# A change to a kernel

A Trainium2 kernel in raw Bass. Each change is traced through the code before it is run; then its result is given, and at the end why.

## The inputs

From the reference program:

~~~python
D_MODEL = 1024
BATCH = 1
SEQ = 256
DEPTH = 2
DEC_BATCH = 8
DEC_SEQ = 4
PAST_LEN = 2048
PAGE_SIZE = 128
N_MIXERS = 2
N_MLSTM_LAYERS = (DEPTH + 1) // 2
N_CMLP_LAYERS = DEPTH // 2
MLSTM_PROJ = 2
MLSTM_INNER = MLSTM_PROJ * D_MODEL
MLSTM_HEADS = 4
MLSTM_HEAD_DIM = MLSTM_INNER // MLSTM_HEADS
QKV_BLOCK = 4
N_QKV_BLOCKS = MLSTM_INNER // QKV_BLOCK
CONV_WIDTH = 4
MLSTM_CHUNK = 64
STAB_INIT = -1e30
CMLP_CHUNK = 128
CMLP_HIDDEN = 4 * D_MODEL
CMLP_HALF = CMLP_HIDDEN // 2
CMLP_GROUPS = 8
CMLP_GROUP_DIM = CMLP_HALF // CMLP_GROUPS
MOE_GROUPS = 4
MOE_EXPERTS_PER_GROUP = 8
MOE_TOP_GROUPS = 1
MOE_TOP_K = 2
MOE_HIDDEN = 512
kernel_name = 'mlstm_gmlp_hier_moe_decoder_step'
~~~

The reference program's inputs, by name, type and shape:

~~~text
x_prompt: float32 [1, 256, 1024]
x_sample: float32 [8, 4, 1024]
state_mlstm_C: float32 [1, 8, 4, 512, 512]
state_mlstm_n: float32 [1, 8, 4, 512]
state_mlstm_m: float32 [1, 8, 4]
state_mlstm_conv: float32 [1, 8, 3, 2048]
norm_mix: float32 [2, 1024]
norm_ffn: float32 [2, 1024]
norm_final: float32 [1024]
mlstm_w_up: float32 [1, 1024, 4096]
mlstm_conv_w: float32 [1, 4, 2048]
mlstm_conv_b: float32 [1, 2048]
mlstm_w_q: float32 [1, 512, 4, 4]
mlstm_w_k: float32 [1, 512, 4, 4]
mlstm_w_v: float32 [1, 512, 4, 4]
mlstm_w_ig: float32 [1, 6144, 4]
mlstm_b_ig: float32 [1, 4]
mlstm_w_fg: float32 [1, 6144, 4]
mlstm_b_fg: float32 [1, 4]
mlstm_skip: float32 [1, 2048]
mlstm_hn_w: float32 [1, 4, 512]
mlstm_w_down: float32 [1, 2048, 1024]
cmlp_w_in: float32 [1, 1024, 4096]
cmlp_b_in: float32 [1, 4096]
cmlp_ln_w: float32 [1, 2048]
cmlp_ln_b: float32 [1, 2048]
cmlp_w_s: float32 [1, 8, 128, 128]
cmlp_b_s: float32 [1, 8, 128]
cmlp_w_out: float32 [1, 2048, 1024]
cmlp_b_out: float32 [1, 1024]
moe_w_rg: float32 [2, 1024, 4]
moe_b_rg: float32 [2, 4]
moe_w_re: float32 [2, 4, 1024, 8]
moe_b_re: float32 [2, 4, 8]
moe_w_gate: float32 [2, 4, 8, 1024, 512]
moe_w_up: float32 [2, 4, 8, 1024, 512]
moe_w_down: float32 [2, 4, 8, 512, 1024]
~~~

## The kernel

This version passes the check below. Parts that the changes do not touch are left out, as marked.

~~~python
from contextlib import ExitStack
import concourse.bass as bass
from concourse import mybir
F32 = mybir.dt.float32
BF16 = mybir.dt.bfloat16
I32 = mybir.dt.int32
ALU = mybir.AluOpType
ACT = mybir.ActivationFunctionType
AX = mybir.AxisListType
P = 128
D = 1024
KD = D // P
NPROMPT = 256
NB = 8
SB = 4
NS = NB * SB
NT = NPROMPT + NS
TOK = [(0, 128), (128, 128), (256, NS)]
INNER = 2048
KI = INNER // P
H = 4
DH = INNER // H
MH = DH // P
XE = 3 + NPROMPT + NB * 7
XS = 3 + NPROMPT
KSCALE = DH ** -0.5
# ... lines 27 to 46 left out
PAGE = 4096
RING = 6
NEG = -1.0e30
ZLAG = 3
UPD = (5, 6, 1, 2)
# ... lines 52 to 58 stand in the diff
def build(nc, A, O):
    with ExitStack() as ctx:
# ... lines 61 to 63 left out
        def s(name):
            if name not in sems:
                sems[name] = ctx.enter_context(nc.semaphore("s_" + name))
            return sems[name]
        def at(t, off, *dims):
            n = 1
            for d in dims:
                n *= d
            v = t[:, off:off + n]
            if len(dims) == 1:
                return v
            if len(dims) == 2:
                return v.rearrange("p (a b) -> p a b", b=dims[1])
            return v.rearrange("p (a b c) -> p a b c", b=dims[1], c=dims[2])
        B = [ctx.enter_context(nc.psum_tensor(f"bank{i}", [P, 512], F32)) for i in range(8)]
        xT = sb("xT", [P, KD, NT])
        hT = sb("hT", [P, KD, NT])
        ident = sb("ident", [P, P])
# ... lines 82 to 85 left out
        bmask = sb("bmask", [P, 32])
        vecs = sb("vecs", [P, 192])
        wr = sb("wr", [P, 2, KD, 36])
        rbias = sb("rbias", [P, 2, 36])
        rows = sb("rows", [P, NT])
        small = sb("small", [P, 64])
# ... lines 92 to 96 left out
        gfold = small[:, 50:58]
# ... lines 98 to 102 left out
        arena = sb("arena", [P, HIGH + 2 * NT])
# ... lines 104 to 106 left out
        after = ring0 + RING * PAGE
# ... lines 108 to 110 left out
        wif = at(arena, 14256, 48, 8)
        nT = at(arena, 14640, MH, 32)
        catA = arena[0:4, 14768:14768 + NT + 8 + NS]
        tm = at(arena, 15096, 3, 12)
# ... lines 115 to 118 left out
        m0 = arena[0:4, 15296:15296 + NB]
        gb = arena[0:4, 15304:15306]
        nst = arena[0:1, 15306:15306 + DH]
        nrow = arena[0:NB, after + 4608:after + 4608 + 2 * DH].rearrange("p (i d) -> p i d", i=2)
        gfinal = arena[:, ring0:ring0 + D]
# ... lines 124 to 131 stand in the diff
        raw_re = at(arena, 12720, 1024)
        raw_rg = at(arena, 13744, 512)
        raw_if = at(arena, after, 2, 512)
        raw_qkv = at(arena, after + 1024, 512)
        raw_vec = at(arena, after + 1536, 2, P)
# ... lines 137 to 146 stand in the diff
        cvout = at(high, 1024, DH)
        vtoks = [at(arena, after + 5632, 2, DH), at(high, 6144, 3, DH)]
        wks = [at(arena, after + 6656, 3, DH), at(high, 7680, 3, DH)]
        vts = [arena[0:NS, 15872:15872 + DH], vtoks[1][0:NS, 2, :]]
        gt = at(high, 6144, 10, NT)
# ... lines 152 to 154 left out
        cv27 = at(high, 9216, KI, 27)
        qz = at(high, 10048, MH, NT)
        fw = at(arena, after + 5632, 48, 8)
# ... lines 158 to 163 stand in the diff
        iota32 = rows[:, 128:160]
        thr8 = rows[:, 160:168]
        place0 = rows[:, 168:170]
# ... lines 167 to 202 left out
        V = {}
# ... lines 204 to 221 left out
        def landed(eng, key, j):
            slot, n = place[key, j]
            eng.wait_ge(s(f"page_landed{slot}"), n)
# ... lines 225 to 234 left out
        def values_of(h, j):
            return vtoks[h % 2][:, j, :] if j < 2 else vts[h % 2]
        def turn_of_spread(h, n):
# ... lines 238 to 243 stand in the diff
        @block.sync
        def _(sp):
# ... lines 246 to 261 left out
            def load_rows(name, n):
                c0 = V[name]
# ... lines 264 to 387 left out
        def _(pool):
            chain = [0]
            def link(ins):
                chain[0] += 1
                ins.then_inc(s("pool_chain"), 1)
                pool.wait_ge(s("pool_chain"), chain[0])
# ... lines 394 to 396 left out
            pool.memset(onesb[:], 1.0).then_inc(s("consts"), 1)
            link(pool.memset(ident[:], 0.0))
            keep(ident[:], [[-1, P]], 0, 1, 1.0, ALU.not_equal).then_inc(s("consts"), 1)
            pool.memset(ones[:], 1.0).then_inc(s("consts"), 1)
            link(pool.memset(bmask[:], 1.0))
            link(keep(bmask[:], [[-4, 32]], 0, 1))
            keep(bmask[:], [[4, 32]], 3, -1).then_inc(s("consts"), 1)
            link(pool.memset(beforeb[:], 1.0))
            keep(beforeb[:], [[1, P]], -1, -1).then_inc(s("consts"), 1)
            pool.memset(xe[:, :, 0:3], 0.0).then_inc(s("consts"), 1)
            link(pool.memset(small[:], 0.0))
            link(pool.memset(eps6, 1e-6))
            pool.memset(eps5, 1e-5).then_inc(s("consts"), 1)
            pool.memset(rows[:], 0.0).then_inc(s("consts"), 1)
            pool.memset(gt[0:96, 0, :], 0.0).then_inc(s("consts"), 1)
            pool.wait_ge(s("consts"), 4)
# ... lines 413 to 426 stand in the diff
            for h in range(2):
                pool.dma_start(nrow[:, h, :], n_in[h]).then_inc(s(f"n_landed{h}"), 16)
            pool.wait_ge(s("cv_out"), 1)
            for k in range(4):
# ... lines 431 to 437 stand in the diff
                           allow_slow_non_contiguous=True).then_inc(s("m_stored"), 16)
            for h in range(H):
# ... lines 440 to 444 left out
                keep(es, [[-SB, NB], [0, SB]], 0, 1).then_inc(s("e_masked"), 1)
# ... lines 446 to 453 left out
            pool.wait_ge(s("gates_pe"), 2)
# ... lines 455 to 468 left out
        def _(act):
            def norm(n):
                act.wait_ge(s("ss"), n // 2)
                act.activation(stdv, B[7][:, 0:NT], ACT.Sqrt, bias=eps6, scale=1.0 / D).then_inc(s("std"), 1)
            act.wait_ge(s("consts"), 7)
# ... lines 474 to 478 left out
            act.activation(xstd, xss, ACT.Sqrt, bias=eps6, scale=1.0 / D).then_inc(s("std"), 1)
            def silu(c):
                act.wait_ge(s("conv"), c + 1)
                act.activation(xc[:, c, 0:NPROMPT], ctmp[:, c % 2, 0:NPROMPT], ACT.Silu).then_inc(s("xc"), 1)
# ... lines 483 to 492 stand in the diff
                act.activation(sample_view(xe[:, m, :])[:, :, 3:7],
                               B[m % 4][:, NPROMPT:NT].rearrange("p (b s) -> p b s", s=SB),
                               ACT.Copy).then_inc(s("xm_out"), 1)
# ... lines 496 to 523 stand in the diff
                j = ORDER[i]
# ... lines 525 to 540 stand in the diff
                act.activation(ibc[:, h, :], B[0][:, NT + 8:NT + 8 + NS], ACT.Exp).then_inc(s("bc_exp"), 1)
            def weights(h):
                if h > 0:
                    act.wait_ge(s("stw"), 3 * h)
                    act.wait_ge(s("num_mm"), 3 * h - 2)
                act.activation(ew[:, 0:256], B[0][:, 0:256], ACT.Exp, scale=-1.0, bias=tm[:, 0, h:h + 1]) \
                    .then_inc(s("e_ready"), 1)
                act.activation(ew[:, 256:384], B[0][:, 128:256], ACT.Exp, scale=-1.0, bias=tm[:, 1, h:h + 1]) \
                    .then_inc(s("e_ready"), 1)
                act.activation(ew[0:NS, 384:416], B[0][0:NS, 256:288], ACT.Exp, scale=-1.0,
                               bias=tm[0:NS, 2, h:h + 1]).then_inc(s("e_ready"), 1)
            def key_out(h, i):
                j = ORDER[i]
                n = TOK[j][1]
                act.wait_ge(s("k_mm"), 3 * h + i + 1)
                act.activation(wks[h % 2][0:n, j, :], B[KEYS[h > 0][i]][0:n, :], ACT.Copy, scale=tm[0:n, j, 8 + h:9 + h]) \
                    .then_inc(s("wk"), 1)
            def spread_out(h, n):
# ... lines 559 to 561 left out
                act.activation((wk8, v8)[n % 2][:, n // 2, :], B[SPREAD[h > 0][n]][:, :], ACT.Copy).then_inc(s("spread_out"), 1)
            def prompt_state_out(h, i):
# ... lines 564 to 567 left out
                act.activation(cst[:, i % 2, :], B[state_bank(h, i)][:, :], ACT.Copy).then_inc(s("cp_out"), 1)
# ... lines 569 to 571 left out
            def prompt_normaliser_out(h):
# ... lines 573 to 575 left out
                act.activation(nst[:].rearrange("o (p i) -> o p i", i=MH), B[3][0:1, :].rearrange("o (i p) -> o p i", i=MH), ACT.Copy).then_inc(s("np_out"), 1)
                act.wait_ge(s("np_out"), h + 1)
                act.dma_start(O["n_p"][0, :, h, :], nst[:]).then_inc(s("np_stored"), 16)
# ... lines 579 to 596 stand in the diff
            weights(0)
            for h in range(H):
                more = h + 1 < H
# ... lines 600 to 694 left out
            for m in range(2 * KI):
                act.wait_ge(s("in_scaled"), m + 1)
                dst = vT[:, m, :] if m < KI else uT[:, m - KI, :]
                act.activation(dst, scaled[:, m % 2, :], ACT.Gelu_apprx_tanh,
                               bias=vec("cmlp_b_in", (m + KI) % (2 * KI))).then_inc(s("gelu"), 1)
# ... lines 700 to 718 left out
        def _(pe):
            mm, tr = pe.matmul, pe.transpose
            def sum_squares(n, k):
                pe.wait_ge(s("sq"), KD * (n - 1) + k + 1)
                ins = mm(B[7][:, 0:NT], ones[:], (hT, sqx)[n == 2][:, k, :], start=(k == 0), stop=(k == KD - 1),
                         skip_group_check=True)
# ... lines 725 to 800 left out
            def router_behind(L):
                def tile(k):
                    if k == 0:
                        pe.wait_ge(s("raw_out"), 6)
                    pe.wait_ge(s("sq"), KD * (2 * L) + k + 1)
                    mm(B[7][0:36, 0:NT], wr[:, L, k, :], xT[:, k, :], start=(k == 0), stop=(k == KD - 1),
                       skip_group_check=True)
                    ins = mm(B[7][64:P, 0:NT], ones[:, 0:64], hT[:, k, :], start=(k == 0), stop=(k == KD - 1),
                             skip_group_check=True)
                    if k == KD - 1:
                        ins.then_inc(s("logits_mm"), 1)
                def after(m):
# ... lines 813 to 816 left out
                return after
# ... lines 818 to 829 stand in the diff
                mm(B[6][32:40, 0:NPROMPT], fw[:, 32 + m, :], xe[:, m, 3:XS], start=(m == 0), stop=(m == KI - 1),
                   skip_group_check=True)
                mm(B[6][64:72, NPROMPT:NT], fw[:, 32 + m, :], xms[:, m, :], start=(m == 0), stop=(m == KI - 1),
                   skip_group_check=True).then_inc(s("gate_part"), 1)
            def behind_up(m):
                if m == 0:
                    small_weights()
                elif m == 2:
                    folded_gates()
                elif m > 2:
# ... lines 840 to 872 stand in the diff
                for c in range(MH):
                    m = MH * h + c
                    lhs = xe[:, m, 3 + t0:3 + t0 + t] if j < 2 else xms[:, m, :]
                    ins = mm(B[VALUES[h > 0][i]][0:t, 128 * c:128 * c + 128], lhs, bd[:, 2, m, :], start=True, stop=True)
# ... lines 877 to 889 stand in the diff
                mm(B[0][:, 0:NT + 8 + NS], ident[0:4, h:h + 1].to_broadcast([4, P]), catA[:, :],
                   start=True, stop=True).then_inc(s("bc_mm"), 1)
            def keys_by_token(h, i):
# ... lines 893 to 899 stand in the diff
                    pe.wait_ge(s("pieces"), 2 * h + turn_of_spread(h, n))
# ... lines 901 to 929 left out
            def between(h, b):
# ... lines 931 to 947 left out
                elif b == 1 and more:
# ... lines 949 to 951 left out
                    keys_by_token(h + 1, 1)
                elif b == 2:
# ... lines 954 to 977 stand in the diff
                    v0, v1 = values_of(h, 0), values_of(h, 1)
# ... lines 979 to 987 left out
                elif b == 7:
# ... lines 989 to 1001 left out
                    else:
# ... lines 1003 to 1005 left out
                        pe.wait_ge(s("np_out"), h + 1)
# ... lines 1007 to 1044 stand in the diff
                    for i in range(MH):
                        mm(B[4][NS * i:NS * i + NS, :], qz[:, i, NS * b:NS * b + NS], cview(q)[:, i, :],
                           start=(b == 0), stop=(b == NB - 1), skip_group_check=True)
# ... lines 1048 to 1057 left out
            pe.wait_ge(s("np_out"), H)
# ... lines 1059 to 1081 left out
            def moe(L, base):
# ... lines 1083 to 1086 left out
                for n in range(6):
                    c, j = divmod(n, 3)
                    t0, t = TOK[j]
# ... lines 1090 to 1132 left out
                def outputs(q, turn, h, j):
# ... lines 1134 to 1137 left out
                    for f in range(MF):
                        for c in range(2):
                            for e in range(2):
                                r = (64 * (j ^ c)) + CAP * e
                                ins = mm(B[4 + c][r:r + CAP, :], hxT[:, j, 64 * f + CAP * e:64 * f + CAP * e + CAP],
                                         w[e][:, f, 512 * c:512 * c + 512], start=(f == 0), stop=(f == MF - 1),
                                         skip_group_check=True)
# ... lines 1145 to 1245 left out
            def final_rows(m, j):
                t0, t = TOK[j]
# ... lines 1248 to 1258 left out
        def _(dve):
            chain = [0]
            def link(ins):
                chain[0] += 1
                ins.then_inc(s("dve_chain"), 1)
                dve.wait_ge(s("dve_chain"), chain[0])
            tt, ts, stt, copy = dve.tensor_tensor, dve.tensor_scalar, dve.scalar_tensor_tensor, dve.tensor_copy
            def raw_copies(n, copies):
                dve.wait_ge(s("raw_tr"), n)
                for dst, src in copies:
                    ins = copy(dst, src)
                ins.then_inc(s("raw_out"), 1)
            dve.wait_ge(s("consts"), 2)
# ... lines 1272 to 1274 left out
            for k in range(KD):
                dve.wait_ge(s("x_tr"), k + 1)
                copy(xT[:, k, :], B[k % 2][:, 0:NT]).then_inc(s("xT"), 1)
# ... lines 1278 to 1281 left out
            dve.wait_ge(s("raw_out"), 1)
            dve.wait_ge(s("xT"), KD)
# ... lines 1284 to 1290 stand in the diff
                            B[5][:, :].rearrange("p (e r k) -> p r k e", e=8, r=8)[:, 4 * i + g, :, :])
                           for i in range(2) for g in range(G)])
            dve.wait_ge(s("consts"), 6)
# ... lines 1294 to 1296 left out
            dve.wait_ge(s("raw_out"), 5)
            wrk = wr[:].rearrange("p i k e -> p (i k) e")
            tt(wrk, wrk, vecs[:, V["norm_ffn"]:V["norm_ffn"] + 2 * KD].unsqueeze(2).to_broadcast([P, 2 * KD, 36]),
               ALU.mult).then_inc(s("raw_out"), 1)
            dve.wait_ge(s("consts"), 7)
            dve.tensor_reduce(gfold, ident[:, 0:96].rearrange("p (g c) -> p c g", g=3)[:, 0:8, :], AX.X, ALU.add) \
                .then_inc(s("masks"), 1)
            def fold_gates():
                dve.wait_ge(s("raw_tr"), 6)
                r = [B[4 + i][:, 0:384].rearrange("p (t n) -> p t n", n=8) for i in range(4)]
                w = [wqkv[:, i, :].unsqueeze(2).to_broadcast([P, 48, 8]) for i in range(4)]
                link(tt(fw, r[0], w[0], ALU.mult))
                for i in range(1, 4):
# ... lines 1310 to 1315 stand in the diff
                    token = ident[0:NS, 16 * half:16 * half + 16].rearrange("p (b s) -> p b s", b=4).unsqueeze(2)
                    for a in range(2):
                        to = spread[:, half, a, :].rearrange("p (b c s) -> p b c s", b=4, c=8)
                        for piece, places in enumerate(PIECES[a]):
# ... lines 1320 to 1331 stand in the diff
                y = ctmp[:, m % 2, 0:W]
                link(ts(y, xe[:, m, 0:W], vec("mlstm_conv_w", m), vec("mlstm_conv_b", m), ALU.mult, ALU.add))
                for i in range(1, 4):
                    ins = stt(y, xe[:, m, i:i + W], vec("mlstm_conv_w", KI * i + m), y, ALU.mult, ALU.add)
# ... lines 1336 to 1402 stand in the diff
                ins.then_inc(s("qz"), 1)
            def scores_and_normaliser(h):
# ... lines 1405 to 1416 left out
            def denominators(h):
                dve.wait_ge(s("num_mm"), 3 * h + 1)
                for j, (_, n) in enumerate(TOK):
                    ts(dden[0:n, j:j + 1], B[3][0:n, j:j + 1], -1.0, None, ALU.mult).then_inc(s("dden"), 1)
# ... lines 1421 to 1438 left out
            def head_statistics(h, j):
# ... lines 1440 to 1443 left out
                link(dve.bn_aggr(headmv[0:n, c, :], lnst[0:n]))
# ... lines 1445 to 1451 stand in the diff
            for h in range(H):
                for b in range(NB):
                    for i in range(MH):
# ... lines 1455 to 1457 left out
                        stt(c, c, decb[:, h, b:b + 1], B[UPD[n % 4]][:, :], ALU.mult, ALU.add).then_inc(s("c_new"), 1)
# ... lines 1459 to 1734 left out
def sample_view_all(xe, first=0):
    return xe[:, :, XS:XE].rearrange("p m (b x) -> p m b x", x=7)[:, :, :, first:first + 3]
# ... lines 1737 to 1750 left out
    arrays, ins, outs = {}, {}, {}
# ... lines 1752 to 1754 left out
        ins[name] = nc.dram_tensor(f"in_{name}", a.shape, _mybir.dt.from_np(a.dtype), kind="ExternalInput").ap()
# ... lines 1756 to 1760 left out
~~~

## The check

Each version is built for the chip and then run in the instruction-level simulator with its race detector on. The run must end, and the outputs must be finite and agree with the reference within bounds. A version can fail by a data race, a semaphore race, a deadlock, NaN or inf, wrong values, a read of memory that it has not written, or a refusal by the build. The simulator fills memory that was never written with NaN and refuses most reads of bytes that still belong to an earlier tile.

## Change 1, to the kernel above

~~~diff
--- before.py
+++ after.py
@@ -52,7 +52,9 @@
 PIECES = ((slice(0, 3), slice(3, 6), slice(6, 8)), (slice(0, 8, 3), slice(1, 8, 3), slice(2, 8, 3)))
 ORDER = (2, 0, 1)
 KEYS = ((5, 6, 4), (3, 0, 3))
-VALUES = ((5, 6, 3), (0, 7, 3))
+VALUES = ((6, 4, 3), (0, 7, 3))
+Q_DVE = (4, 5, 6, 7, 8)
+Q_ACT = tuple(m for m in range(KI) if m not in Q_DVE)
 SPREAD = ((3, 1, 3, 0), (3, 7, 3, 0))
 STATE = (7, 0, 7, 3)
 EARLIER = 1024.0
@@ -124,8 +126,10 @@
         xe = at(arena, 4608, KI, XE)
         xc = at(arena, 0, KI, NT)
         qT = at(arena, 9648, KI, NT)
-        kT = at(arena, after, KI, NT)
-        hhp = [at(arena, after + h * MH * NT, 2, DH) for h in range(H)]
+        bda = at(arena, after, KI, P)
+        qtok = at(arena, after + 2048, DH)
+        qs = at(arena, after + 4096, MH, P)
+        hhp = [at(arena, after + h * 1024, 2, DH) for h in range(H)]
         hhs = [at(arena, 9648 + h * MH * NT, DH) for h in range(H)]
         zs = at(arena, 4608, KI, NT)
         xtok = at(arena, 9648, 3, D)
@@ -137,10 +141,10 @@
         raw_conv = at(arena, after + 1792, INNER)
         high = ring[:, 3:6, :].rearrange("p a b -> p (a b)")
         bd = at(high, 0, 3, KI, P)
-        z1 = at(high, 0, 2, DH)
+        z1 = at(arena, after + 4608, 2, DH)
         snum = at(high, 1024, DH)
-        wk8 = at(high, 2048, 512).bitcast(BF16).rearrange("p (a d) -> p a d", a=2)
-        v8 = at(high, 2560, 512).bitcast(BF16).rearrange("p (a d) -> p a d", a=2)
+        wk8 = at(high, 0, 512).bitcast(BF16).rearrange("p (a d) -> p a d", a=2)
+        v8 = at(high, 512, 512).bitcast(BF16).rearrange("p (a d) -> p a d", a=2)
         pieces = at(arena, 16640, 512).bitcast(BF16).rearrange("p (a d) -> p a d", a=2)
         spread = at(arena, 16384, 256).bitcast(BF16).rearrange("p (h a m) -> p h a m", h=2, a=2)
         fold = at(arena, 17152, NS)
@@ -158,6 +162,9 @@
         fwt = at(arena, after + 6016, 48, 8)
         row_of_block = at(arena, after + 6400, 4, P)
         wqkv = at(high, 10048 + 576, 4, 48)
+        kscaled = at(high, 10816, 4, KI)
+        kq = at(high, 10880, MH, 4, KI)
+        acol = at(high, 11136, MH, KI)
         nraw = at(high, 11200, 512)
         cst = at(high, 11200, 2, DH)
         iota = rows[:, 0:QUAD]
@@ -238,6 +245,15 @@
             return n + 1 if h > 0 or n > 1 else 2 - n
         def state_bank(h, i):
             return STATE[i] if h + 1 < H or i < 2 else (3, 7)[i - 2]
+        def bank_of_query(m):
+            return B[(0, 1, 3)[m % 3] if m < 12 else (1, 3)[m % 2]]
+        def wait_query(eng, m):
+            if m in Q_DVE:
+                eng.wait_ge(s("q_dve"), Q_DVE.index(m) + 1)
+            else:
+                eng.wait_ge(s("q_act"), Q_ACT.index(m) + 1)
+        def by_component(bank, c):
+            return bank.rearrange("t (i c n) -> t i c n", i=MH, c=MH)[:, :, c, :]
         def rows_of(j):
             return xtk[:, j, :] if j < 2 else xts
         block = ctx.enter_context(nc.Block())
@@ -413,14 +429,24 @@
             pool.wait_ge(s("raw_out"), 2)
             for n in range(3):
                 for i in range(4):
-                    by_block = bd[:, n, :, :].rearrange("p m (n d) -> p m n d", d=4)[:, :, :, i]
-                    by_component = bd[:, n, :, 32 * i:32 * i + 32]
+                    block = bd[:, n, :, :].rearrange("p m (n d) -> p m n d", d=4)[:, :, :, i]
+                    component = bd[:, n, :, 32 * i:32 * i + 32]
+                    w = kscaled[:, i, :] if n == 1 else wqkv[:, i, 16 * n:16 * n + 16]
                     pool.tensor_tensor(
-                        by_component if n < 2 else by_block,
-                        wqkv[:, i, 16 * n:16 * n + 16].unsqueeze(2).to_broadcast([P, KI, 32]),
+                        component if n < 2 else block, w.unsqueeze(2).to_broadcast([P, KI, 32]),
                         bmask[:].unsqueeze(1).to_broadcast([P, KI, 32]), ALU.mult).then_inc(s("bd"), 1)
+            pool.wait_ge(s("raw_out"), 8)
+            for i in range(4):
+                pool.tensor_tensor(
+                    bda[:].rearrange("p m (n d) -> p m n d", d=4)[:, :, :, i],
+                    acol[:, i, :].unsqueeze(2).to_broadcast([P, KI, 32]),
+                    bmask[:].unsqueeze(1).to_broadcast([P, KI, 32]), ALU.mult).then_inc(s("bd"), 1)
+            pool.wait_ge(s("xc"), 2 * KI)
+            pool.tensor_copy(cv27[:, :, 0:3], xe[:, :, NPROMPT:NPROMPT + 3]).then_inc(s("cv27"), 1)
+            pool.tensor_copy(cv27[:, :, 3:27].rearrange("p m (b c) -> p m b c", c=3), sample_view_all(xe, 4)) \
+                .then_inc(s("cv27"), 1)
             pool.wait_ge(s("gate_part"), KI)
-            pool.wait_ge(s("bd"), 12)
+            pool.wait_ge(s("bd"), 16)
             pool.memset(qz, 0.0).then_inc(s("consts"), 1)
             n_in = A["state_mlstm_n"][0].rearrange("b h d -> h b d")
             n_out = O["n_s"][0].rearrange("b h d -> h b d")
@@ -431,7 +457,7 @@
                 c0, r0 = DH * k, 32 * k
                 pool.dma_start(O["conv_p"][0, 0][:, c0:c0 + DH], cvout[r0:r0 + 3]).then_inc(s("cv_stored"), 16)
                 pool.dma_start(O["conv_s"][0].rearrange("b c n -> (b c) n")[:, c0:c0 + DH], cvout[r0 + 3:r0 + 27])                     .then_inc(s("cv_stored"), 16)
-            pool.wait_ge(s("gates_dve"), 2)
+            pool.wait_ge(s("gates_dve"), 5)
             pool.dma_start(O["m_p"][0].rearrange("o h -> h o"), rows[32:36, NPROMPT - 1:NPROMPT],
                            allow_slow_non_contiguous=True).then_inc(s("m_stored"), 16)
             pool.dma_start(O["m_s"][0].rearrange("b h -> h b"), rows[32:36, NPROMPT + 3:NT:SB],
@@ -483,10 +509,10 @@
                 act.activation(xc[:, c, NPROMPT:NT].rearrange("p (b s) -> p b s", s=SB),
                                sample_view(ctmp[:, c % 2, :])[:, :, 0:4], ACT.Silu).then_inc(s("xc"), 1)
             def query_out(m):
-                act.wait_ge(s("qkv_mm"), m + 1)
+                act.wait_ge(s("q_mm"), m + 1)
                 if m == 0:
                     act.wait_ge(s("raw_tr"), 5)
-                act.activation(qT[:, m, :], B[m % 2][:, 0:NT], ACT.Copy).then_inc(s("q_out"), 1)
+                act.activation(qT[:, m, :], bank_of_query(m)[:, 0:NT], ACT.Copy).then_inc(s("q_act"), 1)
             for m in range(KI):
                 act.wait_ge(s("xm_mm"), m + 1)
                 act.activation(xe[:, m, 3:XS], B[m % 4][:, 0:NPROMPT], ACT.Copy).then_inc(s("xm_out"), 1)
@@ -496,28 +522,18 @@
                 act.activation(xms[:, m, :], B[m % 4][:, NPROMPT:NT], ACT.Copy).then_inc(s("xm_out"), 1)
                 if m > 0:
                     silu(m - 1)
-            for m in range(5):
-                if m == 2:
-                    silu(KI - 1)
+            for m in range(4):
                 query_out(m)
-                if m < 2:
-                    act.activation(kT[:, m, :], B[2 + m % 2][:, 0:NT], ACT.Copy, scale=KSCALE).then_inc(s("q_out"), 1)
+            silu(KI - 1)
+            act.activation(small[0:1, 60:61], small[0:1, 61:62], ACT.Exp)
             act.wait_ge(s("gate_part"), KI)
             act.wait_ge(s("consts"), 9)
-            for r, c0, c1 in ((0, 0, NT), (32, 0, NPROMPT), (64, NPROMPT, NT)):
-                ins = act.activation(gt[r:r + 8, 0, c0:c1], B[6][r:r + 8, c0:c1], ACT.Copy)
-            ins.then_inc(s("gates_act"), 1)
-            query_out(5)
-            act.activation(small[0:1, 60:61], small[0:1, 61:62], ACT.Exp)
+            act.activation(gt[0:8, 0, :], B[6][0:8, 0:NT], ACT.Copy).then_inc(s("gates_act"), 1)
             act.wait_ge(s("gates_pe"), 1)
-            act.activation(gt[0:4, 1, :], B[4][0:4, 0:NT], ACT.Identity, bias=gb[:, 0:1]).then_inc(s("gates_act"), 1)
-            act.activation(gt[0:4, 2, :], B[5][0:4, 0:NT], ACT.Identity, bias=gb[:, 1:2]).then_inc(s("gates_act"), 1)
-            for m in range(6, 9):
-                query_out(m)
-            act.wait_ge(s("gates_dve"), 1)
+            act.activation(gt[0:4, 3, :], B[5][0:4, 0:NT], ACT.Abs, bias=gb[:, 1:2]).then_inc(s("gates_act"), 1)
+            act.wait_ge(s("gates_act"), 2)
             act.activation(gt[0:4, 4, :], gt[0:4, 3, :], ACT.Exp, scale=-1.0).then_inc(s("gates_act"), 1)
-            query_out(9)
-            act.wait_ge(s("gates_act"), 4)
+            act.wait_ge(s("gates_act"), 3)
             act.wait_ge(s("consts"), 3)
             act.activation(gt[0:4, 3, :], gt[0:4, 4, :], ACT.Ln, bias=ones[0:4, 0:1]).then_inc(s("gates_act"), 1)
             def value_out(h, i):
@@ -525,16 +541,18 @@
                 n = TOK[j][1]
                 act.wait_ge(s("v_mm"), 3 * h + i + 1)
                 act.activation(values_of(h, j)[0:n], B[VALUES[h > 0][i]][0:n, :], ACT.Copy).then_inc(s("vtok"), 1)
-            for m in range(10, KI):
+            for m in range(9, 12):
                 query_out(m)
+            act.wait_ge(s("sq_mm"), 1)
+            act.activation(qtok, B[7][:, :], ACT.Copy).then_inc(s("qs"), 1)
             act.activation(small[0:1, 60:61], small[0:1, 61:62], ACT.Exp)
-            value_out(0, 0)
+            query_out(12)
+            query_out(13)
             value_out(0, 1)
             def by_token(j, n):
                 return B[2][0:TOK[j][1], 128 * j + 32 * n:128 * j + 32 * n + 4]
-            act.wait_ge(s("gates_pe"), 2)
+            act.wait_ge(s("gates_pe"), 3)
             act.activation(tm[0:NS, 2, 8:12], by_token(2, 3), ACT.Exp).then_inc(s("tm"), 1)
-            act.wait_ge(s("tm"), 1)
             def decays(h):
                 act.wait_ge(s("bc_mm"), h + 1)
                 act.activation(decb[:, h, :], B[0][:, NT:NT + 8], ACT.Exp).then_inc(s("bc_exp"), 1)
@@ -579,18 +597,23 @@
             def sample_hidden(h):
                 act.wait_ge(s("nums_mm"), h + 1)
                 act.activation(hhs[h][0:NS], B[7][0:NS, :], ACT.Copy, scale=rden[0:NS, 2:3]).then_inc(s("hh"), 1)
-            key_out(0, 0)
             decays(0)
+            act.wait_ge(s("sq_mm"), 2)
+            act.activation(qs.rearrange("p i t -> p (i t)"), B[7][:, :], ACT.Copy).then_inc(s("qs"), 1)
+            act.wait_ge(s("gates_pe"), 4)
+            for j in range(2):
+                act.activation(tm[:, j, 8:12], by_token(j, 3), ACT.Exp).then_inc(s("tm"), 1)
+            act.wait_ge(s("tm"), 3)
+            key_out(0, 1)
+            key_out(0, 2)
+            query_out(14)
+            query_out(15)
+            value_out(0, 2)
             for j, (_, n) in enumerate(TOK):
                 act.activation(tm[0:n, j, 0:4], by_token(j, 0), ACT.Copy).then_inc(s("tm"), 1)
                 act.activation(tm[0:n, j, 4:8], by_token(j, 1), ACT.Exp, scale=-1.0).then_inc(s("tm"), 1)
-                if j < 2:
-                    act.activation(tm[:, j, 8:12], by_token(j, 3), ACT.Exp).then_inc(s("tm"), 1)
             act.activation(decn[:], B[2][0:NB, 384:384 + H], ACT.Exp).then_inc(s("tm"), 1)
             act.wait_ge(s("tm"), 10)
-            value_out(0, 2)
-            key_out(0, 1)
-            key_out(0, 2)
             spread_out(0, 1)
             spread_out(0, 0)
             act.wait_ge(s("cv_tr"), 1)
@@ -818,12 +841,14 @@
             def folded_gates():
                 pe.wait_ge(s("raw_out"), 5)
                 for i in range(4):
-                    ins = mm(B[4 + i][:, 0:384], row_of_block[:, i, :],
-                             wif[:].rearrange("p t n -> p (t n)"), start=True, stop=True)
+                    mm(B[4 + i][:, 0:384], row_of_block[:, i, :],
+                       wif[:].rearrange("p t n -> p (t n)"), start=True, stop=True)
+                    ins = mm(B[4 + i][:, 384:448], row_of_block[:, i, :],
+                             kscaled[:].rearrange("p d m -> p (d m)"), start=True, stop=True)
                 ins.then_inc(s("raw_tr"), 1)
             def gate_part(m):
                 if m == 0:
-                    pe.wait_ge(s("raw_out"), 7)
+                    pe.wait_ge(s("raw_out"), 8)
                 pe.wait_ge(s("xm_out"), 3 * m + 3)
                 pe.wait_ge(s("xc"), 2 * m + 2)
                 mm(B[6][0:8, 0:NT], fw[:, m, :], xc[:, m, :], start=(m == 0), stop=(m == KI - 1), skip_group_check=True)
@@ -840,33 +865,20 @@
                     gate_part(m - 3)
             dense("up", 4, 4, 512, KD, lambda k: hT[:, k, :], "xm_mm", lambda m: pe.wait_ge(s("xm_out"), 3 * m + 3),
                   first=normed(0), after=behind_up)
-            pe.wait_ge(s("bd"), 12)
-            for m in range(KI):
-                pe.wait_ge(s("xc"), 2 * (m - m % MH + MH))
-                if m < 2:
-                    pe.wait_ge(s("xm_out"), 3 * (KI - 3 + m))
+            def query(m):
+                if m < 3:
+                    pe.wait_ge(s("xm_out"), 3 * (13, 14, 16)[m])
                 else:
-                    pe.wait_ge(s("q_out"), m - 1 + min(m - 2, 2))
+                    wait_query(pe, m - 3 if m < 12 else m - 2)
+                mm(bank_of_query(m)[:, 0:NT], bda[:, m, :], xc[:, m, :], start=True, stop=True).then_inc(s("q_mm"), 1)
+            def sample_queries():
                 for c in range(MH):
-                    mm(B[m % 2][32 * c:32 * c + 32, 0:NT], bd[:, 0, m - m % MH + c, 32 * (m % MH):32 * (m % MH) + 32],
-                       xc[:, m - m % MH + c, :], start=True, stop=True)
-                if m < 2:
-                    pe.wait_ge(s("xm_out"), 3 * (KI - 1 + m))
-                elif m < 4:
-                    pe.wait_ge(s("q_out"), 2 * m - 2)
-                else:
-                    pe.wait_ge(s("k_out"), m - 3)
-                for c in range(MH):
-                    ins = mm(B[2 + m % 2][32 * c:32 * c + 32, 0:NT], bd[:, 1, m - m % MH + c, 32 * (m % MH):32 * (m % MH) + 32],
-                       xc[:, m - m % MH + c, :], start=True, stop=True)
-                ins.then_inc(s("qkv_mm"), 1)
-                if 1 <= m < 4:
-                    gate_part(KI - 4 + m)
-                elif m == 5:
-                    pe.wait_ge(s("gates_act"), 1)
-                    pe.wait_ge(s("masks"), 1)
-                    mm(B[4][0:4, 0:NT], gfold[0:96, 0:4], gt[0:96, 0, :], start=True, stop=True)
-                    mm(B[5][0:4, 0:NT], gfold[0:96, 4:8], gt[0:96, 0, :], start=True, stop=True).then_inc(s("gates_pe"), 1)
+                    for h in range(H):
+                        m = MH * h + c
+                        ins = mm(by_component(B[7][32 * h:32 * h + NS, :], c), xc[:, m, NPROMPT:NT],
+                                 bd[:, 0, m, :].rearrange("p (i n) -> p i n", i=MH), start=True, stop=True,
+                                 skip_group_check=True)
+                ins.then_inc(s("sq_mm"), 1)
             def values_by_token(h, i):
                 j = ORDER[i]
                 t0, t = TOK[j]
@@ -877,13 +889,13 @@
                 ins.then_inc(s("v_mm"), 1)
             def scores(h):
                 for i in range(MH):
-                    mm(B[7][:, 0:256], kT[:, MH * h + i, 0:128], qT[:, MH * h + i, 0:256],
+                    mm(B[7][:, 0:256], xc[:, MH * h + i, 0:128], qT[:, MH * h + i, 0:256],
                        start=(i == 0), stop=(i == MH - 1))
                 for i in range(MH):
-                    mm(B[7][:, 256:384], kT[:, MH * h + i, 128:256], qT[:, MH * h + i, 128:256],
+                    mm(B[7][:, 256:384], xc[:, MH * h + i, 128:256], qT[:, MH * h + i, 128:256],
                        start=(i == 0), stop=(i == MH - 1))
                 for i in range(MH):
-                    ins = mm(B[7][0:NS, 384:416], kT[:, MH * h + i, 256:288], qT[:, MH * h + i, 256:288],
+                    ins = mm(B[7][0:NS, 384:416], xc[:, MH * h + i, 256:288], qT[:, MH * h + i, 256:288],
                              start=(i == 0), stop=(i == MH - 1))
                 ins.then_inc(s("st_mm"), 1)
             def weights(h):
@@ -893,7 +905,10 @@
                 j = ORDER[i]
                 t0, t = TOK[j]
                 for c in range(MH):
-                    ins = tr(B[KEYS[h > 0][i]][0:t, 128 * c:128 * c + 128], kT[:, MH * h + c, t0:t0 + t], ident[:])
+                    m = MH * h + c
+                    ins = mm(by_component(B[KEYS[h > 0][i]][0:t, :], c), xc[:, m, t0:t0 + t],
+                             bd[:, 1, m, :].rearrange("p (i n) -> p i n", i=MH), start=True, stop=True,
+                             skip_group_check=True)
                 ins.then_inc(s("k_mm"), 1)
             def spread_row(h, n):
                 if n < 2:
@@ -954,24 +969,24 @@
                     pe.wait_ge(s("stw"), 3 * h + 3)
                     prompt_state(h, 0)
                     if more:
-                        pe.wait_ge(s("wk"), 3 * h + 4)
+                        pe.wait_ge(s("wk"), 3 * h + 3)
                         keys_by_token(h + 1, 2)
                 elif b == 3 and more:
-                    pe.wait_ge(s("wk"), 3 * h + 5)
+                    pe.wait_ge(s("wk"), 3 * h + 4)
                     values_by_token(h + 1, 0)
                     pe.wait_ge(s("cp_out"), MH * h + 1)
                     values_by_token(h + 1, 1)
                 elif b == 4:
                     if more:
-                        pe.wait_ge(s("wk"), 3 * h + 6)
+                        pe.wait_ge(s("wk"), 3 * h + 5)
                         values_by_token(h + 1, 2)
-                        pe.wait_ge(s("vtok"), 3 * h + 4)
+                        pe.wait_ge(s("vtok"), 3 * h + 3)
                     else:
                         pe.wait_ge(s("spread_out"), 4 * h + 4)
                     prompt_state(h, 1)
                 elif b == 5:
                     if more:
-                        pe.wait_ge(s("vtok"), 3 * h + 6)
+                        pe.wait_ge(s("vtok"), 3 * h + 5)
                     else:
                         pe.wait_ge(s("cp_out"), MH * h + 1)
                     denominators(h)
@@ -1007,38 +1022,71 @@
                         prompt_state(h, 2)
                         pe.wait_ge(s("hh"), 3 * h + 3)
                         prompt_state(h, 3)
-            pe.wait_ge(s("gates_act"), 3)
-            pe.wait_ge(s("k_out"), KI - 2)
+            pe.wait_ge(s("bd"), 16)
+            gate_part(KI - 3)
+            for m in range(4):
+                query(m)
+            gate_part(KI - 2)
+            for m in range(4, 7):
+                query(m)
+            gate_part(KI - 1)
+            for m in range(7, 9):
+                query(m)
+            pe.wait_ge(s("gates_act"), 1)
+            pe.wait_ge(s("gates_dve"), 1)
+            pe.wait_ge(s("masks"), 1)
+            mm(B[5][0:4, 0:NT], gfold[0:96, 4:8], gt[0:96, 0, :], start=True, stop=True).then_inc(s("gates_pe"), 1)
+            mm(B[4][0:4, 0:NT], gfold[0:96, 0:4], gt[0:96, 0, :], start=True, stop=True).then_inc(s("gates_pe"), 1)
             values_by_token(0, 0)
+            sample_queries()
+            for m in range(9, 12):
+                query(m)
+            pe.wait_ge(s("gates_act"), 2)
+            pe.wait_ge(s("gates_dve"), 3)
+            keys_by_token(0, 0)
             values_by_token(0, 1)
-            pe.wait_ge(s("q_out"), KI + 2)
-            pe.wait_ge(s("gates_dve"), 2)
+            for m in range(12, 14):
+                query(m)
+            pe.wait_ge(s("qs"), 1)
+            for i in range(MH):
+                ins = tr(B[7][:, 128 * i:128 * i + 128], qtok[:, 128 * i:128 * i + 128], ident[:])
+            ins.then_inc(s("sq_mm"), 1)
+            pe.wait_ge(s("head0_dve"), 1)
+            keys_by_token(0, 1)
+            query(14)
+            pe.wait_ge(s("gates_dve"), 4)
+            mm(B[2][0:NS, 352:356], rows[96:100, NPROMPT:NT], ident[96:100, 96:100], start=True, stop=True) \
+                .then_inc(s("gates_pe"), 1)
+            wait_query(pe, 9)
+            weights(0)
+            query(15)
+            pe.wait_ge(s("vtok"), 1)
+            keys_by_token(0, 2)
+            pe.wait_ge(s("gates_dve"), 5)
+            pe.wait_ge(s("tm"), 1)
             for j, (t0, n) in enumerate(TOK):
                 tr(B[2][0:n, 128 * j:128 * j + 128], rows[:, t0:t0 + n], ident[:])
             tr(B[2][0:NB, 384:384 + H], catA[0:4, NT:NT + 8], ident[0:4, 0:4]).then_inc(s("gates_pe"), 1)
-            weights(0)
-            pe.wait_ge(s("vtok"), 1)
-            keys_by_token(0, 0)
+            wait_query(pe, 15)
             values_by_token(0, 2)
-            pe.wait_ge(s("vtok"), 2)
-            keys_by_token(0, 1)
-            keys_by_token(0, 2)
             pe.wait_ge(s("masks"), 2)
+            wait_query(pe, 14)
             spread_row(0, 1)
             pe.wait_ge(s("cv27"), 2)
+            pe.wait_ge(s("qs"), 2)
             for c in range(4):
                 for strip in range(4):
                     ins = mm(B[7][32 * strip:32 * strip + 27, 128 * c:128 * c + 128], cv27[:, 4 * strip + c, :], ident[:],
                              start=True, stop=True)
             ins.then_inc(s("cv_tr"), 1)
-            pe.wait_ge(s("vtok"), 3)
+            pe.wait_ge(s("vtok"), 2)
             spread_row(0, 0)
             for h in range(H):
                 pe.wait_ge(s("qz"), 2 * h + 1)
                 if h > 0:
                     pe.wait_ge(s("snum"), h)
                 else:
-                    pe.wait_ge(s("wk"), 3)
+                    pe.wait_ge(s("wk"), 2)
                 for b in range(NB):
                     q = NB * h + b
                     pe.wait_ge(s(f"c_landed{q % 6}"), 16 * (q // 6 + 1))
@@ -1284,7 +1332,10 @@
             for k in range(KD):
                 stt(hT[:, k, :], xT[:, k, :], vecs[:, NORM[0] + k:NORM[0] + k + 1], B[3][:, 0:NT], ALU.mult, ALU.mult) \
                     .then_inc(s("h_norm"), 1)
-            raw_copies(2, [(vecs[:, 16:192], B[7][:, 208:384]), (wqkv, B[7][:, 0:192].rearrange("p (i m) -> p i m", i=4))])
+            dve.wait_ge(s("raw_tr"), 2)
+            raw_qkv_tr = B[7][:, 0:192].rearrange("p (i m) -> p i m", i=4)
+            ts(kscaled, raw_qkv_tr[:, :, 16:32], KSCALE, None, ALU.mult)
+            raw_copies(2, [(vecs[:, 16:192], B[7][:, 208:384]), (wqkv, raw_qkv_tr)])
             raw_copies(3, [(wif[:].rearrange("p t n -> p n t"), B[4][:, 0:384].rearrange("p (n t) -> p n t", n=8)),
                            (nT[:], B[4][:, 384:512].rearrange("p (i r) -> p i r", i=MH))])
             raw_copies(4, [(wr[:, i, :, G + EPG * g:G + EPG * g + EPG],
@@ -1310,6 +1361,11 @@
                     link(tt(fwt, r[i], w[i], ALU.mult))
                     link(tt(fw, fw, fwt, ALU.add))
                 tt(fw[:, 0:16, :], fw[:, 0:16, :], fw[:, 16:32, :], ALU.add).then_inc(s("raw_out"), 1)
+            def fold_keys():
+                for i in range(MH):
+                    ins = tt(kq[:, i], wqkv[:, :, 0:16], B[4 + i][:, 384:448].rearrange("p (d m) -> p d m", d=4), ALU.mult)
+                link(ins)
+                dve.tensor_reduce(acol, kq.rearrange("p i d m -> p i m d"), AX.X, ALU.add).then_inc(s("raw_out"), 1)
             def places_of_pieces():
                 link(dve.memset(spread[0:96], 0.0))
                 for half in range(2):
@@ -1320,12 +1376,22 @@
                             c = to[32 * piece:32 * piece + 32, :, places, :]
                             copy(c, token.to_broadcast([NS, 4, c.shape[2], SB]))
                 dve.tensor_reduce(fold, ident[:].rearrange("p (i s) -> p s i", i=4), AX.X, ALU.add).then_inc(s("masks"), 1)
+            gi, gf, tmp, lf, ones4, fs, a, ap = (gt[0:4, n, :] for n in (1, 2, 3, 4, 5, 6, 7, 8))
+            radd = gt[0:4, 9, :]
+            def scan_constants():
+                link(dve.memset(ones4, 1.0))
+                link(dve.memset(radd, 0.0))
+                link(dve.memset(gt[0:4, 5, NPROMPT:NT:SB], 0.0))
+                link(dve.memset(gt[0:4, 9, NPROMPT:NT:SB], -1.0e38))
             W = XE - 3
             for m in range(KI):
                 if m == 2:
                     fold_gates()
+                    fold_keys()
                 elif m == 5:
                     places_of_pieces()
+                elif m == 6:
+                    scan_constants()
                 dve.wait_ge(s("xm_out"), 3 * m + 3)
                 if m >= 2:
                     dve.wait_ge(s("xc"), 2 * m - 2)
@@ -1336,67 +1402,65 @@
                     if i < 3:
                         link(ins)
                 ins.then_inc(s("conv"), 1)
-            def key_out(m):
-                dve.wait_ge(s("qkv_mm"), m + 1)
-                ts(kT[:, m, :], B[2 + m % 2][:, 0:NT], KSCALE, None, ALU.mult).then_inc(s("k_out"), 1)
-            for m in range(2, 4):
-                key_out(m)
-            dve.wait_ge(s("xc"), 2 * KI)
-            copy(cv27[:, :, 0:3], xe[:, :, NPROMPT:NPROMPT + 3]).then_inc(s("cv27"), 1)
-            copy(cv27[:, :, 3:27].rearrange("p m (b c) -> p m b c", c=3), sample_view_all(xe, 4)).then_inc(s("cv27"), 1)
-            for m in range(4, 7):
-                key_out(m)
-            gi, gf, tmp, lf, ones4, fs, a, ap = (gt[0:4, n, :] for n in (1, 2, 3, 4, 5, 6, 7, 8))
-            radd = gt[0:4, 9, :]
-            dve.wait_ge(s("gates_act"), 1)
-            link(dve.memset(ones4, 1.0))
-            link(dve.memset(radd, 0.0))
-            link(dve.memset(gt[0:4, 5, NPROMPT:NT:SB], 0.0))
-            link(dve.memset(gt[0:4, 9, NPROMPT:NT:SB], -1.0e38))
-            key_out(7)
-            dve.wait_ge(s("gates_act"), 3)
-            link(ts(tmp, gf, -1.0, None, ALU.mult))
-            tt(tmp, tmp, gf, ALU.max).then_inc(s("gates_dve"), 1)
-            for m in range(8, 12):
-                key_out(m)
-            dve.wait_ge(s("gates_act"), 5)
-            link(stt(lf, gf, 0.0, tmp, ALU.min, ALU.subtract))
-            link(dve.tensor_tensor_scan(fs, ones4, lf, 0.0, ALU.mult, ALU.add))
-            key_out(12)
-            link(tt(a, gi, fs, ALU.subtract))
-            link(copy(ap, a))
-            key_out(13)
-            link(tt(gt[0:4, 8, NPROMPT:NT:SB], gt[0:4, 7, NPROMPT:NT:SB], m0[:], ALU.max))
-            Am = catA[:, 0:NT]
-            link(dve.tensor_tensor_scan(Am, radd, ap, NEG, ALU.add, ALU.max))
-            key_out(14)
-            key_out(15)
+            def query_out(m):
+                dve.wait_ge(s("q_mm"), m + 1)
+                copy(qT[:, m, :], bank_of_query(m)[:, 0:NT]).then_inc(s("q_dve"), 1)
+            for m in range(4, 8):
+                query_out(m)
+            dve.wait_ge(s("gate_part"), KI)
+            dve.wait_ge(s("consts"), 9)
+            copy(gt[64:72, 0, NPROMPT:NT], B[6][64:72, NPROMPT:NT])
+            copy(gt[32:40, 0, 0:NPROMPT], B[6][32:40, 0:NPROMPT]).then_inc(s("gates_dve"), 1)
+            query_out(8)
+            dve.wait_ge(s("gates_pe"), 1)
+            ts(gf, B[5][0:4, 0:NT], gb[:, 1:2], None, ALU.add).then_inc(s("gates_dve"), 1)
+            dve.wait_ge(s("gates_pe"), 2)
+            ts(gi, B[4][0:4, 0:NT], gb[:, 0:1], None, ALU.add).then_inc(s("gates_dve"), 1)
             bs = "p (b s) -> p b s"
             def split(h, a):
                 x = (wks[h % 2][0:NS, 2, :], vts[h % 2])[a]
                 if h > 0:
                     dve.wait_ge(s("spread_mm"), 4 * h)
-                dve.wait_ge(s(("wk", "vtok")[a]), 3 * h + 1)
+                if h > 0:
+                    dve.wait_ge(s(("wk", "vtok")[a]), 3 * h)
+                else:
+                    dve.wait_ge(s("head0_dve"), 2 - a)
                 link(copy(pieces[0:32, a, :], x))
                 link(tt(z1[32:64, a, :], x, pieces[0:32, a, :], ALU.subtract))
                 link(copy(pieces[32:64, a, :], z1[32:64, a, :]))
                 tt(pieces[64:96, a, :], z1[32:64, a, :], pieces[32:64, a, :], ALU.subtract).then_inc(s("pieces"), 1)
+            dve.wait_ge(s("v_mm"), 1)
+            copy(vts[0], B[VALUES[0][0]][0:NS, :]).then_inc(s("head0_dve"), 1)
+            split(0, 1)
+            dve.wait_ge(s("gates_act"), 4)
+            dve.wait_ge(s("gates_dve"), 3)
+            link(stt(lf, gf, 0.0, tmp, ALU.min, ALU.subtract))
+            link(dve.tensor_tensor_scan(fs, ones4, lf, 0.0, ALU.mult, ALU.add))
+            link(tt(ap, gi, fs, ALU.subtract))
+            link(tt(gt[0:4, 8, NPROMPT:NT:SB], gt[0:4, 8, NPROMPT:NT:SB], m0[:], ALU.max))
+            Am = catA[:, 0:NT]
+            link(dve.tensor_tensor_scan(Am, radd, ap, NEG, ALU.add, ALU.max))
             Amb = catA[:, NPROMPT:NT].rearrange(bs, s=SB)
             Alast = catA[:, NPROMPT + 3:NT:SB]
+            link(tt(a, gi, fs, ALU.subtract))
             dve.wait_ge(s("consts"), 8)
-            link(tt(catA[:, NT:NT + 8], m0[:], Alast, ALU.subtract))
-            link(tt(catA[:, NT + 8:NT + 8 + NS].rearrange(bs, s=SB), m0[:].unsqueeze(2).to_broadcast([4, NB, SB]), Amb,
-                    ALU.subtract))
-            link(copy(rows[0:4, :], a))
-            link(tt(rows[32:36, :], fs, Am, ALU.add))
-            link(ts(rows[96:100, 0:NPROMPT], gt[0:4, 7, 0:NPROMPT], catA[:, NPROMPT - 1:NPROMPT], None, ALU.subtract))
             tt(rows[96:100, NPROMPT:NT].rearrange(bs, s=SB), gt[0:4, 7, NPROMPT:NT].rearrange(bs, s=SB),
-               Alast.unsqueeze(2).to_broadcast([4, NB, SB]), ALU.subtract).then_inc(s("gates_dve"), 1)
-            split(0, 1)
+               Alast.unsqueeze(2).to_broadcast([4, NB, SB]), ALU.subtract)
+            tt(catA[:, NT:NT + 8], m0[:], Alast, ALU.subtract)
+            tt(catA[:, NT + 8:NT + 8 + NS].rearrange(bs, s=SB), m0[:].unsqueeze(2).to_broadcast([4, NB, SB]), Amb,
+               ALU.subtract).then_inc(s("gates_dve"), 1)
+            ts(rows[96:100, 0:NPROMPT], gt[0:4, 7, 0:NPROMPT], catA[:, NPROMPT - 1:NPROMPT], None, ALU.subtract)
+            copy(rows[0:4, :], a)
+            tt(rows[32:36, :], fs, Am, ALU.add).then_inc(s("gates_dve"), 1)
+            dve.wait_ge(s("tm"), 1)
+            dve.wait_ge(s("k_mm"), 1)
+            ts(wks[0][0:NS, 2, :], B[KEYS[0][0]][0:NS, :], tm[0:NS, 2, 8:9], None, ALU.mult).then_inc(s("head0_dve"), 1)
+            split(0, 0)
             qi = qz[:, :, :].rearrange("p i (b x) -> p i b x", x=36)[:, :, :, 0:SB]
             def queries(h):
                 dve.wait_ge(s("bc_exp"), 2 * h + 2)
-                q = qT[:, MH * h:MH * h + MH, NPROMPT:NT].rearrange("p i (b s) -> p i b s", s=SB)
+                dve.wait_ge(s("qs"), 2)
+                q = qs[:, :, 32 * h:32 * h + NS].rearrange("p i (b s) -> p i b s", s=SB)
                 ib = ibc[:, h, :].rearrange(bs, s=SB)
                 for i in range(MH):
                     ins = tt(qi[:, i], q[:, i], ib, ALU.mult)
@@ -1445,7 +1509,6 @@
                 copy(mvsd[0:n, c:c + 1], headmv[0:n, c, 1:2]).then_inc(s("mv"), 1)
             dve.wait_ge(s("consts"), 10)
             queries(0)
-            split(0, 0)
             dve.wait_ge(s("cv_tr"), 1)
             copy(cvout, B[7][:, :]).then_inc(s("cv_out"), 1)
             dve.wait_ge(s("tm"), 10)
~~~

### Trace

1. Hunks in order.
- Constants: VALUES[0] becomes (6, 4, 3); Q_DVE and Q_ACT are new.
- Views: kT is dropped; `bda`, `qtok`, `qs` are new in `after`; z1, wk8, v8 and hhp move; kscaled, kq and acol are new in `high`.
- Helpers: bank_of_query, wait_query, by_component.
- Pool: bd n=1 scaled, four bda writes (bd 16), cv27 moved here, gates_dve 5.
- Act: query_out, gate chain, qtok/qs copies, reordered tm, key and value evacuations.
- PE: kscaled matmuls in folded_gates, query, sample_queries, keys as matmuls, scores from xc, shifted wk/vtok counts, new prologue.
- DVE: kscaled, fold_keys, scan_constants, query_out, gate work, head-0 value and key.

2. Algebra of `bda`. bd column 32i+b takes `wqkv[:, i, ...]`, so i is the output component and the partition is the input. `row_of_block[:, i, :]` spreads row i of a block, the same use that folded_gates makes of it. Then kq[i] = Wq[d, p]·Wk[d, i]·KSCALE, acol sums over d, and `bda[p, 4n+i]` = (Wkᵀ Wq)[i, p]. `scores` pairs xc with that qT, so the product is kᵀq scaled. Slice 16:32 of raw_qkv_tr is n=1. The product closes.

3. Column order. Keys write bank column 128i+32c+n through by_component. The old transpose put tile i, partition 32c+n, in that same column. sample_queries writes B[7] rows 32h..32h+31 with the same columns; after `tr` of qtok, qs[:, i, 32h:32h+32] holds head h. All 128 rows and 512 columns are written before act reads them. Each element is written once, so the bit clearing of start=True, which the Trainium skill's PSUM page gives as bank by quadrant, costs nothing.

4. Layout in `high` (floats). bd is 0–6144. wk8 0–512 and v8 512–1024 lie on bd n=0, which only sample_queries reads; act waits sq_mm 1 before spread_out. bd n=1 at 2048–4096 stays intact for later heads. wqkv 10624–10816, kscaled to 10880, kq to 11136 and acol to 11200 all lie under qz (10048–11200). The qz memset waits gate_part 16 and bd 16; bd 16 follows raw_out 8, so all readers are done.

5. Layout in `after`. bda 0–2048, qtok to 2560, qs 4096–4608, z1 4608–5632. z1 uses partitions 32–63 and nrow partitions 0–7 of the same columns, so they are disjoint. hhp ends at 4096, below qs. raw_if through raw_conv (to 3840) are consumed by the raw transposes before raw_out 8. bda under hhp[0] and hhp[1] is last read by query(15), earlier on PE than the head loop. Value head 0 at 5632 covers fw, and act has waited gate_part 16.

6. Query banks. query(0) uses B[0], last xm m=12, wait 39; query(1) B[1], 42; query(2) B[3], 48. query(6) waits act's 3; query(9) waits q_dve 3 for 6; query(12) on B[1] waits 10; query(13) on B[3] waits 11; query(14) waits q_act 8, which is 12; query(15) waits 13. Each wait names the bank's previous reader.

7. Gates. raw_out now ends at 8 and gate_part(0) waits 8, so fold_keys has finished with B[6]. Act reads B[6][0:8] while DVE reads 64:72 and 32:40: same bank, different quadrants, which the PSUM page says run clean. PE waits gates_act 1 and gates_dve 1, then writes B[5] (gates_pe 1) and B[4] (2).

8. Do act and DVE collide on B[5]? Act does `act.wait_ge(s("gates_pe"), 1)` then Abs from B[5][0:4]; DVE waits the same count, then `ts(gf, B[5][0:4, 0:NT], ...)`. Nothing orders the two reads. The PSUM page counts a ScalarE read with a VectorE read on one bank and quadrant as a collision on silicon. No write is involved, so there is no data hazard in the memory contents; whether the simulator's detector reports read against read is not settled by the code. This stays open as a risk.

9. Gate values. gt[3] = |gf| (gates_act 2), Exp waits 2, Ln waits 3, DVE waits 4. ap = gi−fs, the max with m0 goes in place, and `a` is computed separately and linked before rows use it. scan_constants write rows 5 and 9 early; the pool memset touches row 0 only. Am is linked before catA differences. DVE now reads gb; the line where gb lands is left out.

10. Deadlock walk. PE: values(0,0), sample queries, queries 9–11, then gates_act 2 and gates_dve 3, which need only gates_pe 1 and 2. keys(0,0) to B[5] and values(0,1) to B[4] follow those reads. qs 1 comes from act after query 11. head0_dve 1 needs v_mm 1. gates_dve 4 needs gates_act 4. gates_pe 3 lets act make tm 1. vtok 1 frees B[4]. gates_dve 5 precedes DVE's wait on tm 1. gates_pe 4 then releases the keys, queries 14 and 15 and v_mm 3. No cycle appears.

11. B[2]. The early matmul writes columns 352:356; PE waits tm 1 before the transposes. Now wk 2 precedes the remaining tm reads of B[2], so does the first state update in B[2] race? The update uses wk8 and v8, produced by spread_out after `act.wait_ge(s("tm"), 10)`. The wait lines for that are left out, but the operands require them. tm totals 1+2+6+1 = 10.

12. Shifted counts. Head 0 gives wk 2 and vtok 2. key(h+1, i) is count 3h+3+i, matching waits 3h+3, 3h+4, 3h+5; vtok likewise; split for h>0 waits 3h. Pieces: turn gives n=1→1 (values first) and n=0→2, matching split(0,1) then split(0,0).

13. Unchanged `pool.wait_ge(s("gates_pe"), 2)` formerly meant the row transposes; they are now count 4. Does pool reach it early? Before it stands the masking loop over all H heads, `keep(es, ...)`, which masks weights act makes only after tm 10, hence after gates_pe 4. The order holds through that chain, though the loop's wait lines are left out.

14. cv27 on pool waits xc 32, after all xm_out on act; PE waits cv27 2 and qs 2 before B[7]. DVE's queries wait qs 2 and consts 10. These close.

15. No certain fault is found. The riskiest access is the double read of B[5], possible only if reads count as conflicts; its later overwrite by keys(0,0) is closed by `pe.wait_ge(s("gates_act"), 2)` and `pe.wait_ge(s("gates_dve"), 3)`. The forecast is a pass, with the bank conflict as the main alternative.

Verdict before the run: it passes the check (chance of passing: 69 in 100).

### Result

The version failed with a data race.

~~~text
PsumBankConflict: PSUM bank conflict (core 0): Activation READ(bank5) and the earlier DVE READ(bank5) both use PSUM bank 5, partitions 0-31, and nothing orders them: the earlier instruction is DVE instruction #143 and engine Activation is only synchronized with DVE instructions through #141.
Prior Instruction I-6069 : DVE TensorScalarPtr wait:S[s_gates_pe]>=1 out=[dt.float32@arena_set+36200:[[50536, 4], [1, 288]]] in=[dt.float32@bank5_set:[[512, 4], [1, 288]], dt.float32@arena_set+15305:[[50536, 4], [1, 1]]] op0=AluOpType.add reverse0=False op1=AluOpType.bypass reverse1=False apply_transpose=False is_tensor_scalar_addr=False is_scalar_tensor_tensor=False is_tensor_tensor_scan=False negate_second_output=False  update:S[s_gates_dve]++1
Current Instruction I-916 : ACT Activation wait:S[s_gates_pe]>=1 out=[dt.float32@arena_set+36488:[[50536, 4], [1, 288]]] in=[dt.float32@bank5_set:[[512, 4], [1, 288]], dt.float32@arena_set+15305:[[50536, 4], [1, 1]], 1, 0] func=ActivationFunctionType.Abs  update:S[s_gates_act]++1
~~~

## Trying a fix

Step 8 found it: Activation I-916, the `ACT.Abs`, and DVE I-6069, the `ts(gf, ...)`, both read bank 5, partitions 0-31, behind only `s_gates_pe` 1. The repair must order them; I-6069 raises `gates_dve` to 2, so the Abs can wait for that.

~~~diff
--- before.py
+++ after.py
@@ -531,4 +531,5 @@
             act.activation(gt[0:8, 0, :], B[6][0:8, 0:NT], ACT.Copy).then_inc(s("gates_act"), 1)
             act.wait_ge(s("gates_pe"), 1)
+            act.wait_ge(s("gates_dve"), 2)
             act.activation(gt[0:4, 3, :], B[5][0:4, 0:NT], ACT.Abs, bias=gb[:, 1:2]).then_inc(s("gates_act"), 1)
             act.wait_ge(s("gates_act"), 2)
~~~

The second `gates_dve` increment marks the end of DVE's bank 5 read, so the Abs can no longer overlap it. DVE needs only `gates_pe` 1, query 8 and act's earlier `gates_act` 1, so no cycle arises, and no count changes. The other shared bank reads of this change are in different quadrants or separated through PE. The remaining risk is a later fault hidden by this early stop, in left-out waits such as those before pool's `gates_pe` 2 or in the head loop. Chance of passing: 69 in 100.

The patched version passed the check.

The run confirms that with the Abs behind `gates_dve` 2 the kernel passes the check; the patched version was not run on a chip. This cures the fault and gives up the overlap of the two bank 5 reads; the Abs now also waits for DVE's `query_out(8)`, which stands before the `gf` read. The forecast's "DVE needs only" is too narrow: `dve.wait_ge(s("gate_part"), KI)` and `dve.wait_ge(s("consts"), 9)` also stand before the `gf` read. They bring no cycle.

## Why change 1 failed

The deciding rule is stated by the Trainium skill's PSUM page and enforced by the check: two engines may not use one bank and 32-partition quadrant at once, reads against reads included.

In the kernel before the change only Act read bank 5 here; DVE derived the absolute value from `gf` in SBUF after `gates_act` 3.

On a chip (not run), overlapping reads would raise `PSUM_COLLISION` and mostly return wrong data.

The trace in hindsight. Step 8 found the exact pair and then misjudged it. It wrote "No write is involved, so there is no data hazard in the memory contents" and left the checker's view "not settled". The PSUM page it cited says that colliding reads mostly get wrong data and names ScalarE read with VectorE read. The check lists a data race among the ways to fail, and the result reports this bank conflict as one. Two waits on `gates_pe` 1 with nothing between the engines were enough to forecast a failure before the run.

Step 15 repeats the error: "No certain fault is found", and it makes the hazard hang on "if reads count as conflicts". It also points to the later overwrite by `keys_by_token(0, 0)`, which was ordered and beside the point. Step 7 had applied the same bank-by-quadrant rule correctly to bank 6, where the quadrants differ; in bank 5 both reads sit on partitions 0–3. The counts 10 for `tm` and 39, 42 and 48 for `xm_out` recount correctly, and the patched version passed without a change to them.

To carry over. When a change lets a second engine evacuate a PSUM result that another engine already reads, check that a semaphore orders the two reads if they share a bank and 32-partition quadrant; waiting on the same matmul count does not.
